# A change to a kernel

A Trainium2 kernel in raw Bass. Each change is traced through the code before it is run; then its result is given, and at the end why.

## The inputs

From the reference program:

~~~python
D_MODEL = 1024
BATCH = 1
SEQ = 256
DEPTH = 2
GRID_W = 64
CTX_LEN = 256
NA_HEADS = 8
NA_HEAD_DIM = 64
NA_WIN_ROWS = 8
NA_WIN_COLS = 16
NA_RPB_ROWS = 2 * NA_WIN_ROWS - 1
NA_RPB_COLS = 2 * NA_WIN_COLS - 1
GQA_HEADS = 8
GQA_KV_HEADS = 2
GQA_HEAD_DIM = 64
Q_BLOCK = 128
ROPE_THETA = 10000.0
HY_WIDTH = 512
HY_SHORT = 3
HY_FILTER_BANDS = 8
HY_FILTER_EMB = 1 + 2 * HY_FILTER_BANDS
HY_FILTER_HIDDEN = 64
HY_FAST_DECAY = 0.3
HY_SLOW_DECAY = 1.5
HY_DECAY_TARGET = 1e-2
PEER_HEADS = 8
PEER_NKEYS = 128
PEER_EXPERTS = PEER_NKEYS * PEER_NKEYS
PEER_DKEY = 256
PEER_TOPK = 16
PEER_CHUNK = 128
N_BRANCHES = 3
NA_WIDTH = NA_HEADS * NA_HEAD_DIM
GQA_Q_WIDTH = GQA_HEADS * GQA_HEAD_DIM
GQA_KV_WIDTH = GQA_KV_HEADS * GQA_HEAD_DIM
IN_SPLITS = (NA_WIDTH, NA_WIDTH, NA_WIDTH, GQA_Q_WIDTH, GQA_KV_WIDTH, GQA_KV_WIDTH, 3 * HY_WIDTH, N_BRANCHES * D_MODEL)
IN_COLS = sum(IN_SPLITS)
ALPHA = (2 * DEPTH) ** 0.25
BETA = (8 * DEPTH) ** -0.25
LN_EPS = 1e-5
RMS_EPS = 1e-6
~~~

The reference program's inputs, by name, type and shape:

~~~text
x: float32 [1, 256, 1024]
c: float32 [1, 1024]
ctx: float32 [1, 256, 1024]
c_ctx: float32 [1024]
w_ada: float32 [2, 1024, 6144]
b_ada: float32 [2, 6144]
w_in: float32 [2, 1024, 6912]
na_rpb: float32 [2, 8, 15, 31]
gqa_q_gain: float32 [2, 64]
gqa_k_gain: float32 [2, 64]
hy_short_w: float32 [2, 3, 1536]
hy_short_b: float32 [2, 1536]
hy_f_w1: float32 [2, 17, 64]
hy_f_b1: float32 [2, 64]
hy_f_freq1: float32 [2, 64]
hy_f_w2: float32 [2, 64, 64]
hy_f_b2: float32 [2, 64]
hy_f_freq2: float32 [2, 64]
hy_f_w3: float32 [2, 64, 1024]
hy_f_b3: float32 [2, 1024]
hy_bias: float32 [2, 512]
w_br_a: float32 [2, 512, 1024]
w_br_b: float32 [2, 512, 1024]
w_br_c: float32 [2, 512, 1024]
w_out: float32 [2, 1024, 1024]
ln1_g: float32 [2, 1024]
ln1_b: float32 [2, 1024]
peer_w_q: float32 [2, 1024, 2048]
peer_sub_keys: float32 [2, 2, 128, 128]
peer_u: float32 [2, 16384, 1024]
peer_v: float32 [2, 16384, 1024]
ln2_g: float32 [2, 1024]
ln2_b: float32 [2, 1024]
~~~

## The kernel

This version passes the check below. Parts that the changes do not touch are left out, as marked.

~~~python
import math
from contextlib import ExitStack
import numpy as np
import concourse.bass as bass
from concourse import mybir
f32 = mybir.dt.float32
f32r = mybir.dt.float32r
u32 = mybir.dt.uint32
ALU = mybir.AluOpType
ACT = mybir.ActivationFunctionType
AX = mybir.AxisListType
P = 128
D = 1024
KT = D // P
DEPTH = 2
TX = 256
NT = 2 * TX // P
# ... lines 18 to 26 left out
PEER_H, NKEYS, TOPK = 8, 128, 16
HP = 2 * PEER_H
SLOTS = PEER_H * TOPK
EXPERTS = NKEYS * NKEYS
# ... lines 31 to 34 left out
BC = 512
SC = 256
# ... lines 37 to 44 left out
NB = 8
# ... lines 46 to 48 left out
        self.eng, self.sem, self.n = eng, sem, 0
# ... lines 50 to 53 left out
def program(nc, a, scratch, out):
    ctx = ExitStack()
    with ctx:
        def sb(name, shape, dt=f32):
            return ctx.enter_context(nc.sbuf_tensor(name, shape, dt))
        def sem(name):
            return ctx.enter_context(nc.semaphore(name))
        arena_at = (nc.sbuf_base + 31) // 32 * 32
        arena = sb("arena", [P, 200 * 256])
        def at(kib, *dims, dt=None):
            n = int(np.prod(dims))
            o = int(kib * 256)
            assert o + n <= 200 * 256
            v = arena[:, o:o + n]
            if dt is not None:
                v = v.bitcast(dt)
            if len(dims) > 1:
                names = "abcde"[:len(dims)]
                v = v.rearrange(f"p ({' '.join(names)}) -> p {' '.join(names)}", **dict(zip(names, dims)))
            return v
        def placed(name, kib, *dims, dt=f32r):
            return nc.alloc_sbuf_tensor_at(name, [P, *dims], dt, offset=arena_at + int(kib * 1024))
        ps = ctx.enter_context(nc.psum_tensor("ps", [P, 8, 512], f32))
# ... lines 77 to 82 left out
        iota16 = sb("iota16", [P, TOPK])
# ... lines 84 to 87 left out
        h_parts = [placed("mixer_h_high", 16, KT, NT * P), placed("mixer_h_low", 32, KT, NT * P)]
        h_whole = placed("mixer_h", 32, KT, NT * P, dt=f32)
        raw = at(48, 2, KT, SC)
        w_parts = [[placed(f"mixer_w_{part}{i}", 64 + 16 * i + 8 * n, KT * SC) for n, part in enumerate(("high", "low"))]
                   for i in range(2)]
        S = dict(placed=placed, h_parts=h_parts, h_whole=h_whole, raw=raw, w_parts=w_parts, nc=nc, a=a, scratch=scratch, out=out, sb=sb, sem=sem, at=at, ps=ps, x=x, ident=ident,
                 ones=ones, ones_but_first=ones_but_first, rope_cos=rope_cos, rope_sin=rope_sin,
                 iota16=iota16, eps_ln=eps_ln, csilu=csilu)
# ... lines 96 to 123 left out
                    stage(l, {**S, "sem": stage_sem, "own": own})
# ... lines 125 to 127 left out
def modulation_and_filter(l, S):
    nc, a, at, ps = S["nc"], S["a"], S["at"], S["ps"]
    def sem(name):
        return S["sem"](f"{name}_f{l}")
    NBLK = 6 * D // BC
    x, ident = S["x"], S["ident"]
    h_parts, hT, raw, w_parts = S["h_parts"], S["h_whole"], S["raw"], S["w_parts"]
# ... lines 135 to 158 left out
    high_ready, low_ready = sem("block_high_ready"), sem("block_low_ready")
    xt_ps, h_raw, h_high, h_low = sem("xt_ps"), sem("h_raw"), sem("h_high"), sem("h_low")
# ... lines 161 to 172 left out
    with nc.Block() as block:
# ... lines 174 to 199 left out
        def _(act):
# ... lines 201 to 222 left out
            mod = S["scratch"]["mod"][l]
            act.wait_ge(ada_added, 2 * D // BC)
            act.dma_start(mod[:, 0:2 * D], brow[0:2, 0:2 * D]).then_inc(first_stored, 16)
# ... lines 226 to 231 left out
            for i in range(2):
                act.activation(w_parts[i][0][:], raw[:, i].rearrange("p k n -> p (k n)"), ACT.Copy).then_inc(high_ready, 1)
            for k in range(KT):
                act.wait_ge(h_raw, k + 1)
                act.activation(h_parts[0][:, k, :], hT[:, k, :], ACT.Copy).then_inc(h_high, 1)
        @block.vector
        def _(dve):
            step = Steps(dve, dve_step)
            if l == 0:
                dve.wait_ge(sig_ready, 1)
                dve.tensor_tensor(csilu[:], cin, csig, ALU.mult).then_inc(silu_ready, 1)
            arg, turns = hid[0:HID, 0], hid[0:HID, 1]
            def add_bias(b):
                part = b * BC // D
                dve.wait_ge(ada_ready, b + 1)
                dve.scalar_tensor_tensor(out=brow[0:2, b * BC:(b + 1) * BC], in0=ps[0:2, b % 2, :],
                                         scalar=1.0 if part in (1, 4) else 0.0, in1=brow[0:2, b * BC:(b + 1) * BC],
                                         op0=ALU.add, op1=ALU.add).then_inc(ada_added, 1)
# ... lines 250 to 262 left out
            for i in range(4):
                dve.wait_ge(k_ps, i + 1)
                dve.tensor_tensor(kk[:, i], ps[:, 2 + i, :], dec[:, i // 2], ALU.mult).then_inc(k_ready, 1)
# ... lines 266 to 268 left out
            for n, m in enumerate(SPECTRA):
                dve.wait_ge(spec_ps, n + 1)
                dve.tensor_tensor(ksp[:, m], ps[:, 2 + n % 4, :], rnorm, ALU.mult).then_inc(spec_ready, 1)
# ... lines 272 to 336 left out
        last = pe.matmul(out, left(i, k), right(j, k), start=(n == 0), stop=(n == len(pairs) - 1))
# ... lines 338 to 347 left out
def mixer(l, S):
    nc, a, at, ps, x, ident = S["nc"], S["a"], S["at"], S["ps"], S["x"], S["ident"]
    def sem(name):
        return S["sem"](f"{name}_m{l}")
    need_ctx = l < DEPTH - 1
    NS = 2 if need_ctx else 1
    NQ = NS * TX
    NQT = NQ // P
    placed = lambda name, kib, *dims, **kw: S["placed"](f"{name}_m{l}", kib, *dims, **kw)
    h_parts, raw, w_parts = S["h_parts"], S["raw"], S["w_parts"]
# ... lines 358 to 383 left out
    conv_in = at(196, 2, NQ)
    sg = at(192, 4, NQ)
    ys = (yaT, ybT, x0T)
    y_parts = [[placed(f"y{n}_high", 148 + 8 * n, CT, NQ), placed(f"y{n}_low", (132, 140, 124)[n], CT, NQ)]
               for n in range(3)]
    mT_parts = [placed("merged_high", 148, KT, NQ), placed("merged_low", 172, KT, NQ)]
    mT = placed("merged", 172, KT, NQ, dt=f32)
# ... lines 391 to 396 stand in the diff
    gains = sbn("gains", [P, 2, DH])
    pad = sbn("pad", [P, 2 * GRID_W])
    mask = sbn("mask", [P, GRID_W])
    ms, rs = sbn("ms", [P, NT, 10]), sbn("rs", [P, NT, 10])
    nmax, rsum = sbn("nmax", [P, 4]), sbn("rsum", [P, 4])
    stats, mv, sd = sbn("stats", [P, 2, 6]), sbn("mv", [P, 2]), sbn("sd", [P, 1])
    blocks = [("in", c0 + SC * i) for c0 in (X0, X1, XV, QB) for i in range(2)] + [("in", KVB)]
# ... lines 404 to 409 left out
    N_MAIN = len(blocks)
    OUT_COLS = (0, 2, 3, 1)
    blocks += [("out", SC * i) for i in OUT_COLS]
    N_BLOCKS = len(blocks)
    AHEAD = 2
# ... lines 415 to 419 left out
    high_ready, low_ready, block_used = sem("high_ready"), sem("low_ready"), sem("block_used")
    y_high, y_low = sem("y_high"), sem("y_low")
    merged_high, merged_low = sem("merged_high_ready"), sem("merged_low_ready")
# ... lines 423 to 430 left out
    uspec_ps, yspec_ready, ytime_ps, hy_done = sem("uspec_ps"), sem("yspec_ready"), sem("ytime_ps"), sem("hy_done")
    ms_ready, root_ready, qk_ready = sem("ms_ready"), sem("root_ready"), sem("qk_ready")
# ... lines 433 to 439 stand in the diff
    dve_step = sem("dve_step")
    jobs = [(kind, 2 * i + c, 2 * b + i, c * P, None) for b, kind in enumerate(("x0", "x1", "xv"))
            for i in range(2) for c in range(2)]
    jobs += [("qb", i, 6 + i, 0, t) for i in range(2) for t in range(NQT)] + [("kvb", 0, 8, 0, t) for t in range(NT)]
    jobs += [(kind, 2 * i + c, b + i, c * P, None) for b, kind in ((9, "qa"), (11, "ka"))
             for i in range(2) for c in range(2)]
    jobs += [("va", i, 13 + i, 0, t) for i in range(2) for t in range(NT)]
# ... lines 447 to 456 left out
    with nc.Block() as block:
        @block.sync
        def _(sp):
            def load(i):
                if i >= AHEAD + 2:
                    sp.wait_ge(low_ready, i - 1 - AHEAD)
                kind, c0 = blocks[i]
                if kind == "out":
                    src = a["w_out"][l].rearrange("(k p) n -> p k n", p=P)[:, :, c0:c0 + SC]
                    dst = raw[:, i % 2]
                elif kind == "in":
                    src = a["w_in"][l].rearrange("(p k) n -> p k n", k=KT)[:, :, c0:c0 + SC]
                    dst = raw[:, i % 2]
                else:
                    br, c0 = c0
                    src = a[("w_br_a", "w_br_b", "w_br_c")[br]][l].rearrange("(k p) n -> p k n", p=P)[:, :, c0:c0 + 2 * SC]
                    dst = raw[:, i % 2].rearrange("p k n -> p (k n)").rearrange("p (k n) -> p k n", k=CT)
                sp.dma_start(dst, src).then_inc(raw_in[i % 2], 16)
            load(AHEAD)
            sp.dma_start(F, a["k_fwd"][:, 0:4:2, 0:FREQ_TILES, :]).then_inc(dft_in, 16)
            sp.dma_start(G, a["k_inv"]).then_inc(dft_in, 16)
            for i in range(AHEAD + 1, N_PROJ):
                load(i)
            sp.wait_ge(rpb_step, 32)
            sp.wait_ge(hy_done, NS)
            for h in range(HEADS):
                for r in range(ROWS):
                    half, row = r % 2, h * RPB_R + 7 - r
                    sp.dma_start(bias[64 * half:64 * half + 64, h, r // 2, :].rearrange("p (a b) -> p a b", a=ROWS),
                                 S["scratch"]["rpb"][l][row:row + ROWS].rearrange("a p b -> p a b")).then_inc(bias_in, 16)
            for i in range(N_PROJ, N_MAIN):
                load(i)
            sp.wait_ge(o_ready, len(units))
            mod = S["scratch"]["mod"][l]
            for s in range(NS):
# ... lines 492 to 498 stand in the diff
            low(parts_of(i)[1][:], raw[:, i % 2].rearrange("p k n -> p (k n)"), parts_of(i)[0][:], low_ready)
        @block.gpsimd
        def _(pool):
# ... lines 502 to 512 left out
            def low(dst, whole, high, sem_):
                pool.tensor_tensor(dst, whole, high.bitcast(f32), ALU.subtract).then_inc(sem_, 1)
            for i in range(AHEAD, N_PROJ + 2):
                block_low(pool, low, i)
            for n in range(3):
                pool.wait_ge(y_high, n + 1)
# ... lines 519 to 535 stand in the diff
                act.dma_start(convw[:, j, :], a["hy_short_w"][l, j].rearrange("(c p) -> p c", p=P),
                               allow_slow_non_contiguous=True).then_inc(small_in, 16)
# ... lines 538 to 541 left out
            act.dma_start(gains[:, 0, :], a["gqa_q_gain"][l].partition_broadcast(P)).then_inc(small_in, 16)
            act.dma_start(gains[:, 1, :], a["gqa_k_gain"][l].partition_broadcast(P)).then_inc(small_in, 16)
            act.dma_start(mask[:], a["k_mask"]).then_inc(small_in, 16)
            act.wait_ge(small_in, 16 * N_SMALL)
            def high(i):
                act.wait_ge(raw_in[i % 2], 16 * (i // 2 + 1 - AHEAD // 2))
# ... lines 548 to 575 left out
            for t in range(NQT):
                act.wait_ge(un_ps, t + 1)
                act.activation(un[:, t, :], ps[:, 6 + t % 2, :], ACT.Copy).then_inc(un_ready, 1)
# ... lines 579 to 596 left out
            for v in range(NV + O_LAG + 1):
                if v < NV:
# ... lines 599 to 602 left out
                    act.activation(prob[:, v % 4, 0:n], ps[:, v % 4, 0:n], ACT.Exp, scale=SCALE, bias=nmax[:, v % 4:v % 4 + 1],
                                   accum_out=rsum[:, v % 4:v % 4 + 1]).then_inc(exp_ready, 1)
# ... lines 605 to 623 left out
            act.wait_ge(hy_done, NS)
            for n in range(3):
                act.activation(y_parts[n][0][:], ys[n], ACT.Copy).then_inc(y_high, 1)
            def high_of_merged(j0, j1):
                for j in range(j0, j1):
                    act.wait_ge(merged, 2 * KT + j + 1)
                    act.activation(mT_parts[0][:, j, :], mT[:, j, :], ACT.Copy).then_inc(merged_high, 1)
            for n in range(3 * KT):
                act.wait_ge(gate_ps, n + 1)
                if n >= 4:
                    act.wait_ge(merged, n - 3)
                act.activation(sg[:, n % 4, :], ps[:, n % 2, 0:NQ], ACT.Sigmoid).then_inc(gate_ready, 1)
                b = N_PROJ + 3 * (n // 4) + (n % 4) // 2
                if n % 2:
                    high(b + 2)
                if n % 4 == 3:
# ... lines 640 to 648 stand in the diff
                act.activation(sd[:], mv[:, 1:2], ACT.Sqrt, bias=S["eps_ln"][:]).then_inc(sd_ready, 1)
        @block.vector
        def _(dve):
# ... lines 652 to 689 left out
            for t in range(NT):
                h0 = 0 if t < NQT else 8
# ... lines 692 to 696 left out
            dve.tensor_scalar(ms[:], ms[:], 1.0 / DH, RMS_EPS, ALU.mult, ALU.add).then_inc(ms_ready, 1)
            dve.wait_ge(root_ready, 1)
            step(dve.reciprocal(rs[:], rs[:]))
            for t in range(NT):
                h0 = 0 if t < NQT else 8
# ... lines 702 to 726 left out
            dve.scalar_tensor_tensor(out=b3, in0=b3, scalar=1.0 / SCALE,
                                     in1=mask[:].unsqueeze(1).broadcast_to([P, HEADS * 2 * ROWS, GRID_W]),
                                     op0=ALU.mult, op1=ALU.add).then_inc(bias_ready, 1)
            for v in range(NV + 1):
                if v < NV:
# ... lines 732 to 739 left out
                    dve.tensor_scalar(nmax[:, v % 4:v % 4 + 1], nmax[:, v % 4:v % 4 + 1], SCALE, None, ALU.mult
                                      ).then_inc(max_ready, 1)
                if v >= 1:
                    w = v - 1
                    n = keys_of(units[w // 2][1])[1] * P
                    dve.wait_ge(exp_ready, w + 1)
# ... lines 746 to 751 stand in the diff
                dve.wait_ge(br_ps, n + 1)
                if b == 0:
                    dve.tensor_tensor(mT[:, j, :], sg[:, n % 4, :], ps[:, 2 + n % 2, 0:NQ], ALU.mult).then_inc(merged, 1)
# ... lines 755 to 760 stand in the diff
                r = resid[:, t % 2]
                y = ps[:, 2 * t:2 * t + 2, :].rearrange("p a b -> p (a b)")
                dve.tensor_tensor(r, y, g1[:, t // 2, :], ALU.mult).then_inc(res_ready, 1)
                dve.wait_ge(res_ready, t + 1)
                step(dve.scalar_tensor_tensor(out=r, in0=x[:, t, :], scalar=ALPHA, in1=r, op0=ALU.mult, op1=ALU.add))
                def root(ins):
# ... lines 767 to 772 stand in the diff
            def arrived(i):
                if i >= AHEAD:
                    pe.wait_ge(low_ready, i + 1 - AHEAD)
# ... lines 776 to 844 left out
            for t in range(NT):
                pe.wait_ge(qk_ready, t + 1)
                for part in ((0, 1) if t < NQT else (1,)):
                    n = gt_index(t, part)
                    if n < 2:
                        pe.wait_ge(yspec_ready, NS)
# ... lines 851 to 858 left out
            pe.wait_ge(gt_ready, gt_index(NT - 1, 1) + 1)
            pe.wait_ge(proj_act, len(jobs))
            pe.wait_ge(hy_done, NS)
            pe.wait_ge(bias_ready, 1)
            for v in range(NV + O_LAG + 1):
                if v < NV:
                    br, s, h = units[v // 2]
                    k0, n = keys_of(s)
# ... lines 867 to 883 left out
                if 0 <= o < NV and o % 2 == 1:
                    u = o // 2
                    br, s, h = units[u]
                    k0, n = keys_of(s)
# ... lines 888 to 909 left out
            def branch(n):
# ... lines 911 to 914 left out
                if n >= 2:
                    pe.wait_ge(merged, n - 1)
# ... lines 917 to 927 left out
            pe.wait_ge(merged, 3 * KT)
            pe.wait_ge(merged_low, KT)
# ... lines 930 to 936 left out
def peer(l, S):
    nc, a, at, ps, x, ident = S["nc"], S["a"], S["at"], S["ps"], S["x"], S["ident"]
    def sem(name):
        return S["sem"](f"{name}_p{l}")
    last_layer = l == DEPTH - 1
    NQT = 2 if last_layer else 4
    NS = NQT // 2
    NQ = NQT * P
# ... lines 945 to 977 stand in the diff
    idx_now = sbn("idx_now", [P, 2, NB], u32)
    act_in = sbn("act_in", [P, SLOTS])
    act_out = sbn("act_out", [P, SLOTS])
    stats, mv, sd = at(150, 2, 6), at(150.25, 2), at(150.5, 1)
# ... lines 982 to 989 stand in the diff
    idx_copied, slot_free = sem("idx_copied"), sem("slot_free")
    gathered = [sem(f"gathered{b}") for b in range(NB)]
    h_in_ps = sem("h_in_ps")
    u_used, v_by_pe, v_by_dve = sem("u_rows_used"), sem("v_rows_by_pe"), sem("v_rows_by_dve")
    gelu_ready, weight_ready, diag_ready = sem("gelu_ready"), sem("weight_ready"), sem("diag_ready")
    acc_read, var_ready, sd_ready, norm_done = sem("acc_read"), sem("var_ready"), sem("sd_ready"), sem("norm_done")
    stored = sem("stored")
    dve_step = sem("dve_step")
    U, V = 0, 1
    TURNS = SLOTS // NB
    DVE_BUFS = (1, 4, 6)
# ... lines 1001 to 1006 stand in the diff
    with nc.Block() as block:
        @block.sync
        def _(sp):
            mod = S["scratch"]["mod"][l]
            def load(r):
                if r >= 2:
# ... lines 1013 to 1025 stand in the diff
            sp.dma_start(ln_b, a["ln2_b"][l].partition_broadcast(P)).then_inc(vec_in, 16)
            if last_layer:
                for t in range(NQT):
                    sp.wait_ge(norm_done, t + 1)
                    sp.dma_start(S["out"][0, t * P:(t + 1) * P, :], x[:, t, :]).then_inc(stored, 16)
                sp.wait_ge(stored, 16 * NQT)
        @block.gpsimd
        def _(pool):
            tables = [a["peer_u"].rearrange("l e d -> (l e) d"), a["peer_v"].rearrange("l e d -> (l e) d")]
            def low(dst, whole, high, sem_):
                pool.tensor_tensor(dst, whole, high.bitcast(f32), ALU.subtract).then_inc(sem_, 1)
            def block_low(c):
                pool.wait_ge(high_ready, c + 1)
                split = lambda z: z.rearrange("p (k n) -> p k n", k=KT)
                low(split(w_parts[c % 2][1][:]), raw[:, c // 2 % 2, :, (c % 2) * P:(c % 2 + 1) * P],
                    split(w_parts[c % 2][0][:]), low_ready)
            for n in range(2 * NQT):
                part = (slice(None), slice(4 * (n % 2), 4 * (n % 2) + 4), slice(n // 2 * P, (n // 2 + 1) * P))
                pool.wait_ge(h_high, n + 1)
# ... lines 1045 to 1053 stand in the diff
                    if buf == 0:
                        pool.tensor_copy(idx_now[:, turn, :], idx[:, t % 2, bass.ds(i * (2 * NB) + b, NB)]
                                         ).then_inc(idx_copied, 1)
                        pool.wait_ge(idx_copied, i * 2 + ((2 * t + kind) * TURNS + turn + 1))
                    if first and turn == 0:
                        if kind == V:
                            pool.wait_ge(u_used, t * SLOTS + SLOTS - NB + b + 1)
                        elif t > 0:
                            pool.wait_ge(*v_used(t - 1, TURNS - 1, buf))
                    else:
                        if kind == U:
                            pool.wait_ge(u_used, i * (2 * NB) + (t * SLOTS + b - NB + 1))
                        else:
                            pool.wait_ge(*v_used(t, i * 2 + (turn - 1), buf))
                        pool.sem_inc(slot_free, 1)
# ... lines 1069 to 1087 stand in the diff
                act.activation(gate[:, t % 2], bv[:], ACT.Exp).then_inc(exp_out, 1)
# ... lines 1089 to 1094 stand in the diff
                if c >= 2:
                    act.wait_ge(q_ps, c - 1)
                act.activation(w_parts[c % 2][0][:].rearrange("p (k n) -> p k n", k=KT),
# ... lines 1098 to 1130 stand in the diff
                def diagonals(i, before=None):
                    for b in PE_BUFS:
                        if before:
                            act.wait_ge(*v_used(*before, b))
                        act.activation(diag[:, b, :], ident[:], ACT.Copy, scale=act_out[:, bass.ds(i * NB + b, 1)]
# ... lines 1136 to 1145 left out
                with act.Fori(FINISH + 1, TURNS) as i:
                    diagonals(i, (t, i - 1))
            take_root(act, NQT - 1)
# ... lines 1149 to 1158 stand in the diff
                step(ins)
                for j in range(n):
                    dve.max_index(pos[:, j, 0:8], top[:, j, 0:8], values[:, j, :])
                    ins = dve.match_replace(left[:, j, :], top[:, j, 0:8], values[:, j, :], LOWEST)
                step(ins)
                for j in range(n):
                    ins = dve.max(top[:, j, 8:16], left[:, j, :])
                step(ins)
                for j in range(n):
# ... lines 1168 to 1217 stand in the diff
                dve.wait_ge(v_by_pe, (t + 1) * PE_ROWS)
                dve.wait_ge(v_by_dve, (t + 1) * DVE_ROWS)
                dve.tensor_tensor(resid, ps[:, 2:4, :].rearrange("p a b -> p (a b)"), g2[:, t // 2, :], ALU.mult)
                dve.tensor_tensor(resid2, ps[:, 4:6, :].rearrange("p a b -> p (a b)"), g2[:, t // 2, :], ALU.mult
                                  ).then_inc(acc_read, 1)
            def add_rows(t, i):
                acc = ps[:, 4:6, :].rearrange("p a b -> p (a b)")
                for n, b in enumerate(DVE_BUFS):
                    dve.wait_ge(gathered[b], i * 16 + 16 * ((2 * t + 1) * TURNS + 1))
# ... lines 1227 to 1236 left out
            def finish(t):
                dve.wait_ge(acc_read, t + 1)
                step(dve.tensor_tensor(resid, resid, resid2, ALU.add))
                step(dve.scalar_tensor_tensor(out=resid, in0=x[:, t, :], scalar=ALPHA, in1=resid, op0=ALU.mult, op1=ALU.add))
                def root(ins):
# ... lines 1242 to 1261 stand in the diff
                dve.wait_ge(weight_ready, t + 1)
# ... lines 1263 to 1275 stand in the diff
                with dve.Fori(FINISH + 1, TURNS) as i:
                    add_rows(t, i)
                if t + 1 < NQT:
                    gates(t + 1)
            take_sum(NQT - 1)
            finish(NQT - 1)
            dve.wait_ge(norm_done, NQT)
        @block.tensor
# ... lines 1284 to 1290 stand in the diff
                    last = pe.transpose(ps[:, 4 + n % 4, k * P:(k + 1) * P], h2[:, t, (k0 + k) * P:(k0 + k + 1) * P], ident[:])
                last.then_inc(ht_ps, 1)
            pe.wait_ge(key_in, 16)
            for q in range(2):
                last = pe.transpose(ps[:, 0, q * P:(q + 1) * P], skn[:, q, :], ident[:])
# ... lines 1296 to 1322 stand in the diff
                def add_rows(i, first=False, last=False):
                    for n, b in enumerate(PE_BUFS):
                        pe.wait_ge(gathered[b], i * 16 + 16 * ((2 * t + 1) * TURNS + 1))
                        pe.wait_ge(diag_ready, i * len(PE_BUFS) + (t * PE_ROWS + n + 1))
                        for half in range(2):
                            ins = pe.matmul(ps[:, 2 + half, :], diag[:, b, :], rows[:, b, half * 512:(half + 1) * 512],
# ... lines 1329 to 1338 left out
def _constants():
# ... lines 1340 to 1349 left out
    N = 2 * L
    n = np.arange(L)
    pos = np.stack([n, (N - n) % N])
# ... lines 1353 to 1390 left out
def kernel(**inputs):
# ... lines 1392 to 1400 left out
    scratch = {
        "mod": [nc.dram_tensor(f"mod{l}", (2, 6 * D), f32, kind="Internal").ap() for l in range(DEPTH)],
        "rpb": [nc.dram_tensor(f"rpb{l}", (HEADS * RPB_R, GRID_W, GRID_W), f32, kind="Internal").ap() for l in range(DEPTH)],
# ... lines 1404 to 1407 left out
~~~

## The check

Each version is built for the chip and then run in the instruction-level simulator with its race detector on. The run must end, and the outputs must be finite and agree with the reference within bounds. A version can fail by a data race, a semaphore race, a deadlock, NaN or inf, wrong values, a read of memory that it has not written, or a refusal by the build. The simulator fills memory that was never written with NaN and refuses most reads of bytes that still belong to an earlier tile.

## Change 1, to the kernel above

~~~diff
--- before.py
+++ after.py
@@ -391,6 +391,8 @@
     g1 = at(96, 2, D)
     ln_g, ln_b = at(104, D), at(108, D)
     resid = at(112, 2, D)
+    mod2 = at(132, 2, 2, D)
+    h2 = at(48, NT, D)
     sbn = lambda n, shape: S["own"].enter_context(nc.sbuf_tensor(f"{n}_m{l}", shape, f32))
     convw = sbn("convw", [P, 4, 12])
     hyb = sbn("hyb", [P, CT])
@@ -433,7 +435,7 @@
     gt_ps, gt_ready = sem("gt_ps"), sem("gt_ready")
     scores_ps, max_ready, exp_ready, prob_ready = sem("scores_ps"), sem("max_ready"), sem("exp_ready"), sem("prob_ready")
     probT_ps, probT_ready, o_ps, o_ready = sem("probT_ps"), sem("probT_ready"), sem("o_ps"), sem("o_ready")
-    vec_in = sem("vec_in")
+    vec_in, mod2_in = sem("vec_in"), sem("mod2_in")
     gate_ps, gate_ready, br_ps, merged = sem("gate_ps"), sem("gate_ready"), sem("br_ps"), sem("merged")
     out_ps, res_ready, var_ready, sd_ready, norm_done = (sem("out_ps"), sem("residual_ready"), sem("var_ready"),
                                                          sem("sd_ready"), sem("norm_done"))
@@ -492,7 +494,13 @@
                 sp.dma_start(g1[:, s, :], mod[s, 2 * D:3 * D].partition_broadcast(P)).then_inc(vec_in, 16)
             sp.dma_start(ln_g, a["ln1_g"][l].partition_broadcast(P)).then_inc(vec_in, 16)
             sp.dma_start(ln_b, a["ln1_b"][l].partition_broadcast(P)).then_inc(vec_in, 16)
-            for i in range(N_MAIN, N_BLOCKS):
+            for i in range(N_MAIN, N_MAIN + 2):
+                load(i)
+            sp.wait_ge(merged, 2 * KT)
+            for s in range(NS):
+                sp.dma_start(mod2[:, 0, s, :], mod[s, 4 * D:5 * D].partition_broadcast(P)).then_inc(mod2_in, 16)
+                sp.dma_start(mod2[:, 1, s, :], mod[s, 3 * D:4 * D].partition_broadcast(P)).then_inc(mod2_in, 16)
+            for i in range(N_MAIN + 2, N_BLOCKS):
                 load(i)
         def block_low(pool, low, i):
             pool.wait_ge(high_ready, i + 1 - AHEAD)
@@ -519,17 +527,8 @@
                 low(y_parts[n][1][:], ys[n], y_parts[n][0][:], y_low)
             for i in range(N_PROJ + 2, N_MAIN - 1):
                 block_low(pool, low, i)
-            def low_of_merged(j0, j1):
-                for j in range(j0, j1):
-                    pool.wait_ge(merged_high, j + 1)
-                    low(mT_parts[1][:, j, :], mT[:, j, :], mT_parts[0][:, j, :], merged_low)
-            low_of_merged(0, 4)
-            for i in range(N_MAIN - 1, N_MAIN + 2):
+            for i in range(N_MAIN - 1, N_BLOCKS):
                 block_low(pool, low, i)
-            low_of_merged(4, 6)
-            block_low(pool, low, N_MAIN + 2)
-            low_of_merged(6, 8)
-            block_low(pool, low, N_MAIN + 3)
         @block.scalar
         def _(act):
             for j in range(3):
@@ -640,9 +639,8 @@
                     high(b + 3)
                 if n == 2 * KT + 4:
                     high_of_merged(0, 4)
-            high_of_merged(4, 6)
             high(N_MAIN + 2)
-            high_of_merged(6, 8)
+            high_of_merged(4, 8)
             high(N_MAIN + 3)
             for t in range(NQT):
                 act.wait_ge(var_ready, t + 1)
@@ -746,6 +744,10 @@
                     step(dve.reciprocal(rsum[:, w % 4:w % 4 + 1], rsum[:, w % 4:w % 4 + 1]))
                     dve.tensor_scalar(prob[:, w % 4, 0:n], prob[:, w % 4, 0:n], rsum[:, w % 4:w % 4 + 1], None, ALU.mult
                                       ).then_inc(prob_ready, 1)
+            def low_of_merged(j):
+                dve.wait_ge(merged_high, j + 1)
+                dve.tensor_tensor(mT_parts[1][:, j, :], mT[:, j, :], mT_parts[0][:, j, :].bitcast(f32), ALU.subtract
+                                  ).then_inc(merged_low, 1)
             for n in range(3 * KT):
                 b, j = n // KT, n % KT
                 dve.wait_ge(gate_ready, n + 1)
@@ -755,6 +757,11 @@
                 else:
                     step(dve.tensor_tensor(sg[:, n % 4, :], sg[:, n % 4, :], ps[:, 2 + n % 2, 0:NQ], ALU.mult))
                     dve.tensor_tensor(mT[:, j, :], mT[:, j, :], sg[:, n % 4, :], ALU.add).then_inc(merged, 1)
+                if n in (2 * KT + 5, 2 * KT + 6):
+                    low_of_merged(2 * (j - 5))
+                    low_of_merged(2 * (j - 5) + 1)
+            for j in range(4, KT):
+                low_of_merged(j)
             dve.wait_ge(vec_in, 16 * (NS + 2))
             for t in range(NQT):
                 dve.wait_ge(out_ps, t + 1)
@@ -767,6 +774,11 @@
                     ins.then_inc(var_ready, 1)
                     dve.wait_ge(sd_ready, t + 1)
                 layer_norm_tail(dve, root, step, r, stats[:], mv[:], sd[:], ln_g, ln_b, x[:, t, :]).then_inc(norm_done, 1)
+                dve.wait_ge(norm_done, t + 1)
+                dve.wait_ge(low_ready, N_BLOCKS - AHEAD)
+                dve.wait_ge(mod2_in, 32 * NS)
+                step(dve.tensor_tensor(h2[:, t, :], x[:, t, :], mod2[:, 0, t // 2, :], ALU.mult))
+                step(dve.tensor_tensor(h2[:, t, :], h2[:, t, :], mod2[:, 1, t // 2, :], ALU.add))
             dve.wait_ge(norm_done, NQT)
         @block.tensor
         def _(pe):
@@ -945,33 +957,32 @@
     placed = lambda name, kib, *dims, **kw: S["placed"](f"{name}_p{l}", kib, *dims, **kw)
     h_parts = [placed("h_high", 16, KT, NT * P), placed("h_low", 32, KT, NT * P)]
     hT = placed("h", 32, KT, NT * P, dt=f32)
-    raw = at(48, 2, KT, SC)
-    w_parts = [[placed(f"w_{part}{i}", 184 + 8 * i + 4 * n, KT * P) for n, part in enumerate(("high", "low"))]
+    h2 = at(48, NT, D)
+    raw = at(64, 2, KT, SC)
+    w_parts = [[placed(f"w_{part}{i}", 152 + 8 * i + 4 * n, KT * P) for n, part in enumerate(("high", "low"))]
                for i in range(2)]
     diag = at(32, NB, P)
-    h2 = at(64, NT, D)
     s_all = at(80, NT, HP, NKEYS)
-    s_left = at(112, HP, NKEYS)
-    cand = at(120, PEER_H, TOPK * TOPK)
-    cand_left = at(128, PEER_H, TOPK * TOPK)
+    s_left = at(112, 2, NKEYS)
+    cand = at(114, 1, TOPK * TOPK)
+    cand_left = at(116, 1, TOPK * TOPK)
+    qT = at(122, 2, 2, NT * P)
     onehot = at(136, SLOTS, TOPK)
     resid, resid2 = at(144, D), at(44, D)
     skn = at(148, 2, P)
     skT = at(149, 2, NKEYS)
-    mod2 = at(152, 2, 2, D)
     g2 = at(152, 2, D)
     ln_g, ln_b = at(160, D), at(164, D)
     rows = at(168, NB, D)
-    qT = at(168, 2, 4, NT * P)
     sbn = lambda n, shape, dt=f32: S["own"].enter_context(nc.sbuf_tensor(f"{n}_p{l}", shape, dt))
     tv = sbn("tv", [P, HP, TOPK])
     ti = sbn("ti", [P, HP, TOPK], u32)
     tif = at(148, HP, TOPK)
     bv = sbn("bv", [P, PEER_H, TOPK])
     bp = sbn("bp", [P, PEER_H, TOPK], u32)
-    part_i = at(37, 2, SLOTS, dt=u32)
-    part_f = at(38, 2, SLOTS)
-    chosen = at(39, 2, SLOTS)
+    part_i = at(118, 2, SLOTS, dt=u32)
+    part_f = at(119, 2, SLOTS)
+    chosen = at(120, 2, SLOTS)
     gsum = sbn("gsum", [P, PEER_H])
     gate = at(40, 2, PEER_H, TOPK)
     idx = sbn("idx", [P, 2, SLOTS], u32)
@@ -982,8 +993,8 @@
     raw_in = [sem(f"wq_in{i}") for i in range(2)]
     high_ready, low_ready = sem("wq_high_ready"), sem("wq_low_ready")
     h_high, h_low = sem("h_high"), sem("h_low")
-    mod_in, vec_in = sem("mod_in"), sem("vec_in")
-    h_ready, ht_ps, ht_ready = sem("h_ready"), sem("ht_ps"), sem("ht_ready")
+    vec_in = sem("vec_in")
+    ht_ps, ht_ready = sem("ht_ps"), sem("ht_ready")
     key_in, key_ps, key_ready = sem("key_in"), sem("key_ps"), sem("key_ready")
     q_ps, q_ready, s_ps, s_ready = sem("q_ps"), sem("q_ready"), sem("s_ps"), sem("s_ready")
     exp_in, exp_out, idx_ready = sem("exp_in"), sem("exp_out"), sem("idx_ready")
@@ -1001,6 +1012,7 @@
     PE_BUFS = tuple(b for b in range(NB) if b not in DVE_BUFS)
     PE_ROWS, DVE_ROWS = TURNS * len(PE_BUFS), TURNS * len(DVE_BUFS)
     LOOKUP, FINISH = PEER_H, PEER_H + 2
+    AHEAD, SPLIT_AHEAD = 2, 3
     def v_used(t, turn, b):
         mine, sem_, rows_ = (PE_BUFS, v_by_pe, PE_ROWS) if b in PE_BUFS else (DVE_BUFS, v_by_dve, DVE_ROWS)
         return sem_, turn * len(mine) + (t * rows_ + mine.index(b) + 1)
@@ -1013,13 +1025,11 @@
                     sp.wait_ge(low_ready, 2 * (r - 1))
                 sp.dma_start(raw[:, r % 2], a["peer_w_q"][l].rearrange("(k p) n -> p k n", p=P)[:, :, r * SC:(r + 1) * SC]
                              ).then_inc(raw_in[r % 2], 16)
-            for s in range(NS):
-                sp.dma_start(mod2[:, 0, s, :], mod[s, 4 * D:5 * D].partition_broadcast(P)).then_inc(mod_in, 16)
-                sp.dma_start(mod2[:, 1, s, :], mod[s, 3 * D:4 * D].partition_broadcast(P)).then_inc(mod_in, 16)
+            load(0)
             sp.dma_start(skn, a["peer_sub_keys"][l].rearrange("q k d -> k q d")).then_inc(key_in, 16)
-            for r in range(8):
+            for r in range(1, PEER_H):
                 load(r)
-            sp.wait_ge(h_ready, NQT)
+            sp.wait_ge(q_ps, HP)
             for s in range(NS):
                 sp.dma_start(g2[:, s, :], mod[s, 5 * D:6 * D].partition_broadcast(P)).then_inc(vec_in, 16)
             sp.dma_start(ln_g, a["ln2_g"][l].partition_broadcast(P)).then_inc(vec_in, 16)
@@ -1045,9 +1055,6 @@
                 low(h_parts[1][part], hT[part], h_parts[0][part], h_low)
                 if n in (1, 3):
                     block_low(n // 2)
-            for c in range(2, HP):
-                block_low(c)
-            pool.wait_ge(s_ready, 4 * NQT)
             def gather(t, kind, i, first=False):
                 for b in range(2 * NB):
                     turn, buf = b // NB, b % NB
@@ -1069,19 +1076,29 @@
                     pool.indirect_dma_start(out=rows[:, buf, :], out_offset=None, in_=tables[kind],
                                             in_offset=bass.IndirectOffsetOnAxis(ap=idx_now[:, turn, buf:buf + 1], axis=0),
                                             ).then_inc(gathered[buf], 16)
-            for t in range(NQT):
-                pool.wait_ge(idx_ready, t + 1)
+            for c in range(2, 2 * SPLIT_AHEAD):
+                block_low(c)
+            for h in range(PEER_H):
+                for c in range(2 * (h + SPLIT_AHEAD), min(2 * (h + SPLIT_AHEAD + 1), HP)):
+                    block_low(c)
+                pool.wait_ge(idx_ready, h + 1)
+                gather(0, U, h, first=(h == 0))
+            gather(0, V, 0, first=True)
+            with pool.Fori(1, TURNS // 2) as i:
+                gather(0, V, i)
+            for t in range(1, NQT):
+                pool.wait_ge(idx_ready, PEER_H + t)
                 for kind in (U, V):
                     gather(t, kind, 0, first=True)
                     with pool.Fori(1, TURNS // 2) as i:
                         gather(t, kind, i)
         @block.scalar
         def _(act):
-            def scores_out(act, b):
+            def scores_out(act, h):
                 for t in range(NQT):
-                    n = b * NQT + t
+                    n = h * NQT + t
                     act.wait_ge(s_ps, n + 1)
-                    act.activation(s_all[:, t, 4 * b:4 * b + 4, :], ps[:, 4 + n % 4, :].rearrange("p (a b) -> p a b", b=P),
+                    act.activation(s_all[:, t, 2 * h:2 * h + 2, :], ps[:, 4 + n % 4, 0:2 * P].rearrange("p (a b) -> p a b", b=P),
                                    ACT.Copy).then_inc(s_ready, 1)
             def take_exp(act, t):
                 act.wait_ge(exp_in, t + 1)
@@ -1089,6 +1106,9 @@
             def take_root(act, t):
                 act.wait_ge(var_ready, t + 1)
                 act.activation(sd, mv[:, 1:2], ACT.Sqrt, bias=S["eps_ln"][:]).then_inc(sd_ready, 1)
+            def h_to_psum(t):
+                act.activation(ps[:, 0, :], h2[:, t, 0:512], ACT.Copy)
+                act.activation(ps[:, 1, :], h2[:, t, 512:1024], ACT.Copy).then_inc(h_in_ps, 1)
             def high(c):
                 if c % 2 == 0:
                     act.wait_ge(raw_in[c // 2 % 2], 16 * (c // 4 + 1))
@@ -1098,33 +1118,32 @@
                                raw[:, c // 2 % 2, :, (c % 2) * P:(c % 2 + 1) * P], ACT.Copy).then_inc(high_ready, 1)
             for n in range(2 * NQT):
                 t, k0 = n // 2, 4 * (n % 2)
-                act.wait_ge(ht_ps, n + 1)
                 part = (slice(None), slice(k0, k0 + 4), slice(t * P, (t + 1) * P))
-                act.activation(hT[part], ps[:, 4 + n % 4, :].rearrange("p (a b) -> p a b", b=P), ACT.Copy).then_inc(ht_ready, 1)
                 act.wait_ge(ht_ready, n + 1)
                 act.activation(h_parts[0][part], hT[part], ACT.Copy).then_inc(h_high, 1)
                 if n in (1, 3):
                     high(n // 2)
             act.wait_ge(key_ps, 1)
             act.activation(skT, ps[:, 0, 0:2 * P].rearrange("p (a b) -> p a b", b=P), ACT.Copy).then_inc(key_ready, 1)
-            for b in range(4):
-                for c in range(4 * b, 4 * b + 4):
+            act.wait_ge(key_ready, 1)
+            h_to_psum(0)
+            for h in range(PEER_H):
+                for c in (2 * h, 2 * h + 1):
                     act.wait_ge(q_ps, c + 1)
-                    if b >= 2 and c % 4 == 0:
-                        act.wait_ge(s_ps, NQT * (b - 1))
-                    act.activation(qT[:, b % 2, c % 4, 0:NQ], ps[:, 2 + c % 2, 0:NQ], ACT.Copy).then_inc(q_ready, 1)
+                    if h >= 2:
+                        act.wait_ge(s_ps, NQT * (h - 1))
+                    act.activation(qT[:, h % 2, c % 2, 0:NQ], ps[:, 2 + c % 2, 0:NQ], ACT.Copy).then_inc(q_ready, 1)
                     if c + 2 < HP:
                         high(c + 2)
-                if b >= 1:
-                    scores_out(act, b - 1)
-            scores_out(act, 3)
+                if h >= 1:
+                    scores_out(act, h - 1)
+            scores_out(act, PEER_H - 1)
             for t in range(NQT):
                 if t == 0:
                     take_exp(act, 0)
                 if t > 0:
                     act.wait_ge(u_used, t * SLOTS)
-                act.activation(ps[:, 0, :], h2[:, t, 0:512], ACT.Copy)
-                act.activation(ps[:, 1, :], h2[:, t, 512:1024], ACT.Copy).then_inc(h_in_ps, 1)
+                    h_to_psum(t)
                 act.wait_ge(u_used, (t + 1) * SLOTS)
                 act.activation(act_out[:], act_in[:], ACT.Gelu).then_inc(gelu_ready, 1)
                 act.wait_ge(weight_ready, t + 1)
@@ -1149,10 +1168,11 @@
         @block.vector
         def _(dve):
             step = Steps(dve, dve_step)
-            dve.wait_ge(mod_in, 32 * NS)
-            for t in range(NQT):
-                step(dve.tensor_tensor(h2[:, t, :], x[:, t, :], mod2[:, 0, t // 2, :], ALU.mult))
-                dve.tensor_tensor(h2[:, t, :], h2[:, t, :], mod2[:, 1, t // 2, :], ALU.add).then_inc(h_ready, 1)
+            for n in range(2 * NQT):
+                t, k0 = n // 2, 4 * (n % 2)
+                dve.wait_ge(ht_ps, n + 1)
+                dve.tensor_copy(hT[:, k0:k0 + 4, t * P:(t + 1) * P], ps[:, 4 + n % 4, :].rearrange("p (a b) -> p a b", b=P)
+                                ).then_inc(ht_ready, 1)
             def best16(values, left, top, pos, n):
                 for j in range(n):
                     ins = dve.max(top[:, j, 0:8], values[:, j, :])
@@ -1168,50 +1188,56 @@
                     ins = dve.max_index(pos[:, j, 8:16], top[:, j, 8:16], left[:, j, :])
                 step(ins)
             pair = lambda z, p: z.rearrange("p (h q) k -> p h q k", q=2)[:, :, p, :]
-            def top_k_of_heads(t, h0, n):
-                rows_ = slice(2 * h0, 2 * (h0 + n))
-                heads = slice(h0, h0 + n)
-                shape = [P, n, TOPK, TOPK]
-                best16(s_all[:, t, rows_], s_left[:, rows_], tv[:, rows_], ti[:, rows_], 2 * n)
-                dve.tensor_copy(tif[:, rows_], ti[:, rows_])
-                step(dve.tensor_tensor(cand[:, heads].rearrange("p h (i j) -> p h i j", i=TOPK),
-                                       pair(tv[:, rows_], 0).unsqueeze(3).broadcast_to(shape),
-                                       pair(tv[:, rows_], 1).unsqueeze(2).broadcast_to(shape), ALU.add))
-                best16(cand[:, heads], cand_left[:, heads], bv[:, heads], bp[:, heads], n)
+            def best_keys(t, h):
+                halves = slice(2 * h, 2 * h + 2)
+                shape = [P, 1, TOPK, TOPK]
+                best16(s_all[:, t, halves], s_left, tv[:, halves], ti[:, halves], 2)
+                dve.tensor_copy(tif[:, halves], ti[:, halves])
+                step(dve.tensor_tensor(cand.rearrange("p h (i j) -> p h i j", i=TOPK),
+                                       pair(tv[:, halves], 0).unsqueeze(3).broadcast_to(shape),
+                                       pair(tv[:, halves], 1).unsqueeze(2).broadcast_to(shape), ALU.add))
+            def best_pairs(h):
+                best16(cand, cand_left, bv[:, h:h + 1], bp[:, h:h + 1], 1)
             def softmax_arguments():
                 step(dve.tensor_copy(gsum[:], bv[:, :, 0]))
                 dve.tensor_tensor(bv[:], bv[:], gsum[:].unsqueeze(2).broadcast_to([P, PEER_H, TOPK]), ALU.subtract
                                   ).then_inc(exp_in, 1)
-                pos = bp[:].rearrange("p h k -> p (h k)")
-                dve.tensor_scalar(part_i[:, 0, :], pos, 4, None, ALU.logical_shift_right)
-                step(dve.tensor_scalar(part_i[:, 1, :], pos, 15, None, ALU.bitwise_and))
-                step(dve.tensor_copy(part_f, part_i))
-            def look_up(p):
-                step(dve.tensor_tensor(onehot, part_f[:, p, :].unsqueeze(2).broadcast_to([P, SLOTS, TOPK]),
-                                       S["iota16"][:].unsqueeze(1).broadcast_to([P, SLOTS, TOPK]), ALU.is_equal))
-                oh = onehot.rearrange("p (h k) j -> p h k j", h=PEER_H)
-                step(dve.tensor_tensor(oh, oh, pair(tif, p).unsqueeze(2).broadcast_to([P, PEER_H, TOPK, TOPK]), ALU.mult))
-                step(dve.tensor_reduce(chosen[:, p, :], onehot, AX.X, ALU.add))
-            def experts(t):
-                step(dve.tensor_scalar(chosen[:, 0, :], chosen[:, 0, :], float(NKEYS), float(l * EXPERTS), ALU.mult, ALU.add))
-                step(dve.tensor_tensor(chosen[:, 0, :], chosen[:, 0, :], chosen[:, 1, :], ALU.add))
-                dve.tensor_copy(idx[:, t % 2, :], chosen[:, 0, :]).then_inc(idx_ready, 1)
+            def places(h0, n):
+                slots = slice(h0 * TOPK, (h0 + n) * TOPK)
+                pos = bp[:].rearrange("p h k -> p (h k)")[:, slots]
+                dve.tensor_scalar(part_i[:, 0, slots], pos, 4, None, ALU.logical_shift_right)
+                step(dve.tensor_scalar(part_i[:, 1, slots], pos, 15, None, ALU.bitwise_and))
+                step(dve.tensor_copy(part_f[:, :, slots], part_i[:, :, slots]))
+            def look_up(p, h0, n):
+                slots = slice(h0 * TOPK, (h0 + n) * TOPK)
+                oh = onehot[:, slots, :]
+                step(dve.tensor_tensor(oh, part_f[:, p, slots].unsqueeze(2).broadcast_to([P, n * TOPK, TOPK]),
+                                       S["iota16"][:].unsqueeze(1).broadcast_to([P, n * TOPK, TOPK]), ALU.is_equal))
+                by_head = oh.rearrange("p (h k) j -> p h k j", h=n)
+                step(dve.tensor_tensor(by_head, by_head, pair(tif[:, 2 * h0:2 * (h0 + n)], p).unsqueeze(2).broadcast_to(
+                    [P, n, TOPK, TOPK]), ALU.mult))
+                step(dve.tensor_reduce(chosen[:, p, slots], oh, AX.X, ALU.add))
+            def experts(t, h0, n):
+                slots = slice(h0 * TOPK, (h0 + n) * TOPK)
+                step(dve.tensor_scalar(chosen[:, 0, slots], chosen[:, 0, slots], float(NKEYS), float(l * EXPERTS),
+                                       ALU.mult, ALU.add))
+                step(dve.tensor_tensor(chosen[:, 0, slots], chosen[:, 0, slots], chosen[:, 1, slots], ALU.add))
+                dve.tensor_copy(idx[:, t % 2, slots], chosen[:, 0, slots]).then_inc(idx_ready, 1)
             def gates(t):
                 dve.wait_ge(exp_out, t + 1)
                 step(dve.tensor_reduce(gsum[:], gate[:, t % 2], AX.X, ALU.add))
                 step(dve.reciprocal(gsum[:], gsum[:]))
                 step(dve.tensor_tensor(gate[:, t % 2], gate[:, t % 2],
                                        gsum[:].unsqueeze(2).broadcast_to([P, PEER_H, TOPK]), ALU.mult))
-            for b in range(4):
-                dve.wait_ge(s_ready, b * NQT + 1)
-                top_k_of_heads(0, 2 * b, 2)
-            dve.wait_ge(s_ready, 4 * NQT)
-            softmax_arguments()
-            look_up(0)
-            look_up(1)
-            experts(0)
-            gates(0)
-            dve.wait_ge(vec_in, 16 * (NS + 2))
+            def first_tile_keys(h):
+                dve.wait_ge(s_ready, h * NQT + 1)
+                best_keys(0, h)
+            def first_tile_experts(h):
+                best_pairs(h)
+                places(h, 1)
+                look_up(0, h, 1)
+                look_up(1, h, 1)
+                experts(0, h, 1)
             def take_sum(t):
                 if t > 0:
                     dve.wait_ge(norm_done, t)
@@ -1242,20 +1268,35 @@
                     ins.then_inc(var_ready, 1)
                     dve.wait_ge(sd_ready, t + 1)
                 layer_norm_tail(dve, root, step, resid, stats, mv, sd, ln_g, ln_b, x[:, t, :]).then_inc(norm_done, 1)
+            def dot(t, i):
+                for b in range(NB):
+                    dve.wait_ge(gathered[b], i * 16 + 16 * (t * 2 * TURNS + 1))
+                    dve.scalar_tensor_tensor(out=rows[:, b, :], in0=rows[:, b, :], scalar=1.0,
+                                             in1=ps[:, 0:2, :].rearrange("p a b -> p (a b)"),
+                                             op0=ALU.mult, op1=ALU.mult,
+                                             accum_out=act_in[:, bass.ds(i * NB + b, 1)]).then_inc(u_used, 1)
             for t in range(NQT):
-                dve.wait_ge(h_in_ps, t + 1)
-                if t > 0:
+                if t == 0:
+                    for h in range(AHEAD):
+                        first_tile_keys(h)
+                        first_tile_experts(h)
+                    dve.wait_ge(h_in_ps, 1)
+                    for h in range(PEER_H):
+                        dot(0, 2 * h)
+                        if h + AHEAD < PEER_H:
+                            first_tile_keys(h + AHEAD)
+                        dot(0, 2 * h + 1)
+                        if h + AHEAD < PEER_H:
+                            first_tile_experts(h + AHEAD)
+                    softmax_arguments()
+                    gates(0)
+                    dve.wait_ge(vec_in, 16 * (NS + 2))
+                else:
+                    dve.wait_ge(h_in_ps, t + 1)
                     take_sum(t - 1)
                     dve.wait_ge(diag_ready, t * PE_ROWS)
-                def dot(i):
-                    for b in range(NB):
-                        dve.wait_ge(gathered[b], i * 16 + 16 * (t * 2 * TURNS + 1))
-                        dve.scalar_tensor_tensor(out=rows[:, b, :], in0=rows[:, b, :], scalar=1.0,
-                                                 in1=ps[:, 0:2, :].rearrange("p a b -> p (a b)"),
-                                                 op0=ALU.mult, op1=ALU.mult,
-                                                 accum_out=act_in[:, bass.ds(i * NB + b, 1)]).then_inc(u_used, 1)
-                with dve.Fori(0, TURNS) as i:
-                    dot(i)
+                    with dve.Fori(0, TURNS) as i:
+                        dot(t, i)
                 dve.wait_ge(gelu_ready, t + 1)
                 dve.tensor_tensor(act_out[:], act_out[:], gate[:, t % 2].rearrange("p h k -> p (h k)"), ALU.mult
                                   ).then_inc(weight_ready, 1)
@@ -1263,13 +1304,15 @@
                 for turn in range(FINISH + 1):
                     if t + 1 < NQT:
                         if turn < PEER_H:
-                            top_k_of_heads(t + 1, turn, 1)
+                            best_keys(t + 1, turn)
+                            best_pairs(turn)
                         elif turn == LOOKUP:
                             softmax_arguments()
-                            look_up(0)
+                            places(0, PEER_H)
+                            look_up(0, 0, PEER_H)
                         elif turn == LOOKUP + 1:
-                            look_up(1)
-                            experts(t + 1)
+                            look_up(1, 0, PEER_H)
+                            experts(t + 1, 0, PEER_H)
                     if turn == FINISH and t > 0:
                         finish(t - 1)
                     add_rows(t, turn)
@@ -1284,7 +1327,6 @@
         def _(pe):
             for n in range(2 * NQT):
                 t, k0 = n // 2, 4 * (n % 2)
-                pe.wait_ge(h_ready, t + 1)
                 if n >= 4:
                     pe.wait_ge(ht_ready, n - 3)
                 for k in range(4):
@@ -1296,27 +1338,27 @@
             last.then_inc(key_ps, 1)
             pe.wait_ge(h_low, 2 * NQT)
             pe.wait_ge(key_ready, 1)
-            def scores(b):
-                pe.wait_ge(q_ready, 4 * (b + 1))
+            def scores(h):
+                pe.wait_ge(q_ready, 2 * (h + 1))
                 for t in range(NQT):
-                    n = b * NQT + t
+                    n = h * NQT + t
                     if n >= 4:
                         pe.wait_ge(s_ready, n - 3)
-                    for c in range(4):
-                        last = pe.matmul(ps[:, 4 + n % 4, c * P:(c + 1) * P], qT[:, b % 2, c, t * P:(t + 1) * P],
-                                         skT[:, c % 2, :], start=True, stop=True)
+                    for c in range(2):
+                        last = pe.matmul(ps[:, 4 + n % 4, c * P:(c + 1) * P], qT[:, h % 2, c, t * P:(t + 1) * P],
+                                         skT[:, c, :], start=True, stop=True)
                     last.then_inc(s_ps, 1)
-            for b in range(4):
-                for c in range(4 * b, 4 * b + 4):
+            for h in range(PEER_H):
+                for c in (2 * h, 2 * h + 1):
                     pe.wait_ge(low_ready, c + 1)
                     if c >= 2:
                         pe.wait_ge(q_ready, c - 1)
                     w = [z[:].rearrange("p (k n) -> p k n", k=KT) for z in w_parts[c % 2]]
                     split_product(pe, ps[:, 2 + c % 2, 0:NQ], lambda p, k: w[p][:, k, :],
                                   lambda p, k: h_parts[p][:, k, 0:NQ], KT).then_inc(q_ps, 1)
-                if b >= 1:
-                    scores(b - 1)
-            scores(3)
+                if h >= 1:
+                    scores(h - 1)
+            scores(PEER_H - 1)
             for t in range(NQT):
                 if t > 0:
                     pe.wait_ge(acc_read, t)
~~~

### Trace

1. The hunks, in order.
- Mixer: new `mod2` at 132 and `h2` at 48; new semaphore `mod2_in`.
- SP loads mod rows 3D..5D after `merged` reaches 16, between out blocks 2 and 3.
- Pool loses `low_of_merged`; ACT merges its last two `high_of_merged` calls; DVE takes over the low parts.
- DVE computes `h2` after each norm.
- Peer: arena moved (`raw` 64, `w_parts` 152, `qT` 122, small scratch 112 to 121); `mod_in` and `h_ready` removed.
- SP load order changes and g2/ln wait on `q_ps`; Pool interleaves block lows with tile 0 gathers.
- ACT and PE work per head; DVE copies `hT`.
- DVE top-k is per head, interleaved with `dot`; `idx_ready` gets 8 counts for tile 0.

2. Mixer `mod2`: 2·2·1024·4 = 16 KiB, 132 to 148. It covers `y0_low` (132 to 140) and `y1_low` (140 to 148). Can the DMA land while PE reads them? `sp.wait_ge(merged, 2 * KT)` needs DVE's n=15, which waited `br_ps` 16. Branches 0 and 1 are finished; branch 2 uses `y2_low` at 124 to 132. Closed on the printed lines. The definition of `parts_of`, and any extra slots it has, is left out.

3. Mixer `h2`: 48 to 64, exactly the `raw` pair. DVE waits `low_ready, N_BLOCKS - AHEAD`. Pool lowers every block from AHEAD to N_BLOCKS-1, which gives that count, and each low follows ACT's high of the same block. No raw reader or DMA remains. `mod2_in` reaches 2·NS·16 = 32·NS, as waited. `x` is covered by `norm_done, t + 1`, and both products go through `step`. The mod rows lie in the same DRAM tensor as g1's 2D..3D; the final stores of the modulation stage are left out.

4. Low of merged on DVE. `mT` and `mT_parts[1]` share 172, so the subtraction is in place with equal patterns. `low_of_merged(j)` waits `merged_high` j+1, whose ACT copy waited `merged` 17+j. At n=21 DVE handles j=0,1 and at n=22 j=2,3. ACT runs `high_of_merged(0,4)` at n=20, needing `merged` 20 (n=19 done), and DVE at n=21 already needs ACT's later gate 21. No cycle.

5. Can the tail deadlock? j=4..7 need ACT's `high_of_merged(4, 8)`, placed after `high(N_MAIN + 2)`. PE waits `merged_low, KT` before the out products. If block N_MAIN+2 had to wait for PE to use block N_MAIN, this would hang. The old order had `high_of_merged(6, 8)` behind the same `high(N_MAIN + 2)` and the same PE wait, so the dependency already existed in a completing kernel. Its raw data needs only `merged` 16 and the low of block N_MAIN. Pool no longer waits on merged data. No new edge closes a cycle.

6. Peer arena: h_high 16–32, hT/h_low 32–48, h2 48–64, raw 64–80, s_all 80–112, s_left 112–113, cand 114–115, cand_left 116–117, part_i 118–119, part_f 119–120, chosen 120–121, qT 122–130, onehot 136–144, resid 144–148, skn/tif 148–149, skT 149–150, w_parts 152–168, rows 168–200. g2 and ln over w_parts wait `q_ps` 16, so every product is done. tif over skn: DVE writes it after `s_ready` 1, which follows `key_ps`. gate (40), diag (32) and resid2 (44) lie in h_low; all come after head 7's scores, hence after the last q product. Rows no longer overlap qT, so the removed Pool wait on `s_ready` protected nothing that remains.

7. PSUM. `hT` comes from banks 4..7 by DVE; PE reuses them for scores only after `h_low` 2·NQT. Keys use bank 0; ACT reads it, waits `key_ready`, then `h_to_psum(0)` fills 0 and 1. Only DVE's dots touch those afterwards, after `h_in_ps`. Q uses 2 and 3 with `q_ready`; scores use 4+n%4 with `s_ready` n-3. DVE's rows in 4 and 5 come after gelu. Separate banks, as the Trainium skill's PSUM page demands of concurrent engines.

8. Interleaving, first trips. Keys(0) needs scores(0), after c=2,3; keys(1) needs scores(1), after c=4,5. Pool has lowered 0..5 before waiting `idx_ready`. Keys(2), after `dot(0, 0)`, needs scores(2), after c=6,7; Pool lowers 6,7 ahead of gather 0. Middle, h=3: keys(5) needs c up to 13, which Pool lowers ahead of gather 3. Those lows wait ACT highs, which depend on PE and SP but never on DVE dots. Last: h=5 to 7 have no lows left, and keys(7) uses the final `scores(PEER_H - 1)`. No cycle.

9. Gather counts. Head h uses `idx` slots 16h..16h+15, released by `idx_ready` h+1. For h=1, b=0 the wait is 16-8+1 = 9, the use of slot 8 in buffer 0. For h=7, b=15 it is 112+15-7 = 120, slot 119. V first waits 121+b. Fori 1..7 completes V. `idx_copied` runs 2h+turn+1, then from 17. Overwriting `idx_now[:, turn]` follows a wait proving the older DMAs of that row set complete. Later tiles wait 8+t, matching 8 increments plus one each.

10. Does DVE read `s_all` of tile 1 too early? The old `s_ready, 4*NQT` is gone, and keys(7) waits only 7·NQT+1. Before `best_keys(1, ...)`, `gates(0)` waits `exp_out` 1; ACT issues that exp after all of scores_out(7). The Trainium skill's PSUM page calls ScalarE's queue strict FIFO, and an attached increment fires on completion; `gelu_ready` adds a second later ACT signal. The ordering is indirect but present.

11. Shapes: `pair` over two halves gives [P,1,16], broadcast to [P,1,16,16]; `onehot[:, slots, :]` splits into n·16. Values at slots 16h line up with head h. Steps separate part_i, part_f, onehot and chosen. qT[h%2] is rewritten after `s_ps` NQT·(h-1), covering head h-2. The last layer has NQT=2 throughout with NS=1, and h2 is written for just those tiles.

12. No fault is found. The riskiest accesses are the early `mod2` load, closed by `merged` 16 on printed lines, and the `s_all` reads, closed by `exp_out`. The left-out `parts_of` placement is the remaining doubt. The forecast is a pass.

Verdict before the run: it passes the check (chance of passing: 80 in 100).

### Result

The version passed the check.

## Why change 1 passed

A near version failed with a data race:

~~~text
PsumBankConflict: PSUM bank conflict (core 0): Activation READ(ps) and the earlier DVE READ(ps) both use PSUM bank 4, partitions 0-31, and nothing orders them: the earlier instruction is DVE instruction #529 and engine Activation is only synchronized with DVE instructions through #528.
Prior Instruction I-9078 : DVE TensorCopy wait:S[ht_ps_p0]>=1 out=[dt.float32@h_p0_5794_set:[[4096, 128], [512, 4], [1, 128]]] in=[dt.float32@ps_set+2048:[[4096, 128], [1, 512]]]  update:S[ht_ready_p0]++1
[cut]
~~~

From that version to this one (the hunks that bear on the fault; 8 others are left out):

~~~diff
--- before.py
+++ after.py
@@ -1117,7 +1119,7 @@
             for n in range(2 * NQT):
                 t, k0 = n // 2, 4 * (n % 2)
-                act.wait_ge(ht_ps, n + 1)
-                act.activation(h_parts[0][:, k0:k0 + 4, t * P:(t + 1) * P],
-                               ps[:, 4 + n % 4, :].rearrange("p (a b) -> p a b", b=P), ACT.Copy).then_inc(h_high, 1)
+                part = (slice(None), slice(k0, k0 + 4), slice(t * P, (t + 1) * P))
+                act.wait_ge(ht_ready, n + 1)
+                act.activation(h_parts[0][part], hT[part], ACT.Copy).then_inc(h_high, 1)
                 if n in (1, 3):
                     high(n // 2)
@@ -1321,5 +1330,4 @@
                 if n >= 4:
                     pe.wait_ge(ht_ready, n - 3)
-                    pe.wait_ge(h_high, n - 3)
                 for k in range(4):
                     last = pe.transpose(ps[:, 4 + n % 4, k * P:(k + 1) * P], h2[:, t, (k0 + k) * P:(k0 + k + 1) * P], ident[:])
~~~

The easiest break is the split of `hT` in the peer stage. PE transposes `h2` into bank `4 + n % 4`. DVE waits `ht_ps`, copies that bank to `hT` and increments `ht_ready`. ACT now executes `act.wait_ge(ht_ready, n + 1)` and reads `hT[part]` from SBUF, so one engine alone reads the bank.

The near version had ACT wait `ht_ps` and read `ps[:, 4 + n % 4, :]` itself. DVE's TensorCopy waits `S[ht_ps_p0]>=1` on the same bank, so one PE increment released both readers. The message names that pair: an Activation READ and the DVE READ in I-9078, bank 4, with Activation synchronized only through DVE #528. Equal data does not help. The message applies the bank rule to two reads, and the Trainium skill's PSUM page includes reads against reads on one bank and quadrant.

PE's reuse of the bank from n=4 needs only `pe.wait_ge(ht_ready, n - 3)`: at n=4 that is 1, DVE's copy of n=0. With ACT out of the bank, the extra `h_high` wait has nothing left to guard. The later score matmuls into banks 4 to 7 follow `h_low` 2·NQT.

On a chip. No chip run of this version is shown, and a pass in the simulator leaves that open.

The trace in hindsight. The forecast was right. Step 7 comes closest: DVE drains banks 4 to 7. It never says that ACT reads `hT` only after `ht_ready`, so the deciding access is covered by half, and step 12 ranks other accesses riskiest.

Step 7, "Only DVE's dots touch those afterwards", is false: for t>0 ACT rewrites banks 0 and 1 with `h_to_psum(t)`, after `u_used` t·128.

Step 8, "never on DVE dots", is false: `high(14)` needs `load(7)`, which waits `low_ready` 12. Pool lowers c=10,11 only after gather 1, whose last wait is `u_used` 24. Those dots come earlier, so no cycle results.

Steps 2 and 12 leave `parts_of` open; the pass settles that for the simulator.

To carry over. When a PSUM evacuation moves to another engine, check that every other reader of that bank moves to the SBUF copy or is ordered with the evacuation, for instance by waiting for the evacuation's own semaphore, because two unordered reads by different engines on one bank and quadrant also conflict.
